# A change to a kernel

A Trainium2 kernel in raw Bass. Each change is traced through the code before it is run; then its result is given, and at the end why.

## The inputs

From the reference program:

~~~python
D_MODEL = 1024
BATCH = 1
SEQ = 512
DEPTH = 2
CHUNK = 64
N_MIXERS = 2
N_A = (DEPTH + 1) // 2
N_B = DEPTH // 2
N_HEADS_A = 16
HEAD_DIM_A = D_MODEL // N_HEADS_A
Q_BLOCK = 128
D_RNN = D_MODEL
N_BLOCKS_B = 8
BLOCK_B = D_RNN // N_BLOCKS_B
CONV_B = 4
LRU_C = 8.0
D_FF = 2816
CONV_F = 3
D_PLE = 256
LN_EPS = 1e-5
ALPHA = (2.0 * DEPTH) ** 0.25
BETA = (8.0 * DEPTH) ** -0.25
kernel_name = "fox_rglru_deepnorm_convffn_hybrid"
~~~

The reference program's inputs, by name, type and shape:

~~~text
x: float32 [1, 512, 1024]
p: float32 [2, 1, 512, 256]
a_w_in: float32 [1, 1024, 3088]
a_b_f: float32 [1, 16]
a_w_out: float32 [1, 1024, 1024]
b_w_in: float32 [1, 1024, 2048]
b_conv_w: float32 [1, 4, 1024]
b_conv_b: float32 [1, 1024]
b_w_a: float32 [1, 8, 128, 128]
b_b_a: float32 [1, 8, 128]
b_w_i: float32 [1, 8, 128, 128]
b_b_i: float32 [1, 8, 128]
b_lam: float32 [1, 1024]
b_w_out: float32 [1, 1024, 1024]
f_w_up: float32 [2, 1024, 5632]
f_conv_w: float32 [2, 3, 5632]
f_conv_b: float32 [2, 5632]
f_w_down: float32 [2, 2816, 1024]
ln1_g: float32 [2, 1024]
ln1_b: float32 [2, 1024]
ln2_g: float32 [2, 1024]
ln2_b: float32 [2, 1024]
ple_w: float32 [2, 256, 1024]
ple_gate_w: float32 [2, 1024, 1024]
ple_gate_b: float32 [2, 1024]
~~~

## The kernel

This version passes the check below. Parts that the changes do not touch are left out, as marked.

~~~python
from contextlib import ExitStack
import concourse.bass as bass
from concourse import mybir
F32 = mybir.dt.float32
F32R = mybir.dt.float32r
BF16 = mybir.dt.bfloat16
ALU = mybir.AluOpType
ACT = mybir.ActivationFunctionType
AX_X = mybir.AxisListType.X
P = 128
SEQ = 512
D_MODEL = 1024
# ... lines 13 to 15 left out
D_FF = 2816
D_PLE = 256
CONV_F = 3
CONV_B = 4
LN_EPS = 1e-5
ALPHA = (2.0 * DEPTH) ** 0.25
KT = D_MODEL // P
FT = D_FF // P
PAIRS = HEADS // 2
PLE_TILES = D_PLE // P
QT = SEQ // P
UNIT = KT * P
ROW = SEQ * 4
PRE = 8
# ... lines 30 to 37 stand in the diff
PIECES = 4
WARM_UP = 11
SUM_AT = 5
TURN_AT = 2
# ... lines 42 to 57 left out
COLS = {}
def _columns():
    at = 0
    for layer in range(DEPTH):
# ... lines 62 to 66 left out
        COLS[name] = at
        at += n
    return at
N_COLS = _columns()
class Phase:
# ... lines 72 to 87 left out
    def done(self, i, r):
        return i * len(self.slots) + (self.first + r + 1 + SLOTS)
def plan():
    ring, apart = [3, 0, 1, 2], [7, 4, 5, 6]
    want = [("qkv", [0, 1, 2], PAIRS)]
    for layer in range(DEPTH):
# ... lines 94 to 99 left out
    phases, first, filled = {}, 0, [0] * SLOTS
    last_split, last_used = [-SLOTS] * SLOTS, [-SLOTS] * SLOTS
    for name, slots, iters in want:
# ... lines 103 to 105 left out
        before, at = list(filled), first
# ... lines 107 to 115 left out
        phases[name] = Phase(slots, iters, first, before, split_lead, used_lead, split_first, used_first, own)
# ... lines 117 to 120 left out
def fold_before(r):
    last = [n for n in range(r) if fold_stage(n) == fold_stage(r)]
    return last[-1] if last else None
def hybrid_trunk_kernel(nc, xT, pT, w_square, w_down, w_forget, b_forget, w_lru, columns, outT):
    phases = plan()
    with ExitStack() as ctx:
        def sem(name):
            return ctx.enter_context(nc.semaphore(name))
# ... lines 129 to 132 left out
        def place(name, shape, dt, where=None):
            n = 4 if dt != BF16 else 2
            for k in shape[1:]:
                n *= k
            n = (n + 63) // 64 * 64
            where = at if where is None else where
            t = nc.alloc_sbuf_tensor_at(name, shape, dt, offset=where[0])
            where[0] += n
            assert where[0] <= start + size, name
            return t
# ... lines 143 to 160 left out
        tmp = place("tmp", [P, 4, SEQ], F32)
# ... lines 162 to 165 left out
        shared = at[0]
        assert x_hi_at % ROW == 0 and tmp_at % ROW == 0 and shared % ROW == 0
        small = [shared + 2 * FT * SEQ * 4]
        cols = place("cols", [P, N_COLS], F32, small)
# ... lines 170 to 179 stand in the diff
        in_hi = place("in_hi", [P, KT, SEQ], F32R, a)
        in_lo = place("in_lo", [P, KT, SEQ], F32R, a)
        b = list(a)
        a = [shared]
# ... lines 184 to 215 left out
        banks = [ctx.enter_context(nc.psum_tensor(f"bank{n}", [P, SEQ], F32)) for n in range(8)]
        rows_dram = nc.dram_tensor("norm_rows", (DEPTH, 32, P), F32, kind="Internal").ap()
        c_dram = nc.dram_tensor("forget_rows", (HEADS, 2, SEQ), F32, kind="Internal").ap()
        unit_loaded = [sem(f"unit_loaded{s}") for s in range(SLOTS)]
        fold_loaded = [sem(f"fold_loaded{s}") for s in range(FOLD_STAGES)]
# ... lines 221 to 227 stand in the diff
        fg_w_loaded, fg_b_loaded, cols_loaded = sem("fg_w_loaded"), sem("fg_b_loaded"), sem("cols_loaded")
        fg_padded, pick_set, first_high = sem("fg_padded"), sem("pick_set"), sem("first_high")
        consts_set, warm_set = sem("consts_set"), sem("warm_set")
        x_hi_ready, x_lo_ready = sem("x_hi_ready"), sem("x_lo_ready")
        mix_hi_ready, mix_lo_ready = sem("mix_hi_ready"), sem("mix_lo_ready")
        fg_done, fg_chan, fg_turned, fg_abs, fg_exp, fg_steps, fg_summed, fg_rows = (
            sem(n) for n in ("fg_done", "fg_chan", "fg_turned", "fg_abs", "fg_exp", "fg_steps", "fg_summed",
                             "fg_rows"))
        fg_stored, row_loaded = sem("fg_stored"), sem("row_loaded")
        q_read, q_ready, kv_read, k_ready = sem("q_read"), sem("q_ready"), sem("kv_read"), sem("k_ready")
        vt_done, vt_read = sem("vt_done"), sem("vt_read")
        s_done, max_ready, exp_ready, probs_ready = (sem("s_done"), sem("max_ready"), sem("exp_ready"),
                                                     sem("probs_ready"))
        pt_done, pt_read, pv_done = sem("pt_done"), sem("pt_read"), sem("pv_done")
        o_read = sem("o_read")
        tile_read = {n: sem(f"{n}_read") for n in phases if n not in ("qkv", "rgx", "rgg")}
        flat_done, flat_read, flat_stored, rows_loaded = (
            sem(n) for n in ("flat_done", "flat_read", "flat_stored", "rows_loaded"))
        block_turned, x_tok_ready = sem("block_turned"), sem("x_tok_ready")
        sum_done, var_ready, dev_ready, norm_ready, turn_done, ln_hi, ln_lo, x_back = (
            sem(n) for n in ("sum_done", "var_ready", "dev_ready", "norm_ready", "turn_done", "ln_hi", "ln_lo",
                             "x_back"))
        conv_first, conv_done, gelu_done, h_ready, h_hi_ready, h_lo_ready = (
            sem(n) for n in ("conv_first", "conv_done", "gelu_done", "h_ready", "h_hi_ready", "h_lo_ready"))
        p_loaded, p_hi_ready, p_lo_ready, gated, emb_added = (
            sem(n) for n in ("p_loaded", "p_hi_ready", "p_lo_ready", "gated", "emb_added"))
        lru_w_loaded = sem("lru_w_loaded")
        lam_exp, lam_abs = sem("lam_exp"), sem("lam_abs")
        rg_first, rg_conv, rg_gates, rg_sig, rg_input, rg_sqrt, rg_state, rg_gelu, rg_y = (
            sem(n) for n in ("rg_first", "rg_conv", "rg_gates", "rg_sig", "rg_input", "rg_sqrt", "rg_state",
                             "rg_gelu", "rg_y"))
        emb_done = sem("emb_done")
        last_part, stored = sem("last_part"), sem("stored")
# ... lines 261 to 265 left out
        def four(bank):
            return bank[:].rearrange("p (a n) -> p a n", a=4)
        def block_of(tile, t, half):
            return tile[:, 4 * half:4 * half + 4, t * P:(t + 1) * P]
        def part_of(part):
            return slice(part * SEQ // 2, (part + 1) * SEQ // 2)
# ... lines 272 to 279 left out
        def pair_of(unit):
            return unit.rearrange("p (a b n) -> p a b n", a=4, b=2)
        def fold_fills(layer, r):
# ... lines 283 to 292 stand in the diff
        def _(sp):
            for n in range(3):
                sp.dma_start(x[:, 2 * n:2 * n + 2, :], xT[:, 2 * n:2 * n + 2, :]).then_inc(x_loaded[n], 16)
# ... lines 296 to 307 left out
            def down_loads(layer, ph):
                for r in range(FOLD_UNITS):
                    last = fold_before(r)
                    if r < SLOTS:
                        sp.wait_ge(unit_split, ph.stage_free(0, r))
                    elif last is not None:
                        sp.wait_ge(unit_split, ph.done(0, last))
                    else:
                        sp.wait_ge(unit_used, phases[f"up{layer}"].done(2 * FT // 4 - 1, 3))
                    half = 1 - r % 2 if r < FOLD else r % 2
                    sp.dma_start(staged(r).rearrange("p (a n) -> p a n", a=4),
                                 down_unit(layer, half, r % FOLD // 2)).then_inc(fold_loaded[fold_stage(r)], 16)
                for r in range(FOLD_UNITS, len(ph.slots)):
                    s, n = ph.slots[r], r - FOLD_UNITS
                    last = [m for m in range(FOLD_UNITS) if fold_stage(m) == s][-1] if n < SLOTS else r - SLOTS
                    sp.wait_ge(unit_split, ph.done(0, last))
# ... lines 324 to 327 left out
            for name, ph in phases.items():
# ... lines 329 to 332 left out
                for i in rounds(sp, ph):
                    for r, place_at in enumerate(ph.slots):
# ... lines 335 to 338 left out
                        to = stage[:, s, :]
                        if name.startswith("out"):
# ... lines 341 to 343 left out
                            to = to.rearrange("p (a n) -> p a n", a=4)
# ... lines 345 to 366 left out
            for part in range(2):
                sp.wait_ge(emb_added, 2 * KT + part)
                to = part_of(part)
# ... lines 370 to 372 left out
        def _(pool):
# ... lines 374 to 390 left out
            for ph in phases.values():
                for i in rounds(pool, ph):
                    for r, place_at in enumerate(ph.slots):
# ... lines 394 to 408 left out
                        for c in range(0, UNIT, UNIT // PIECES):
                            to = slice(c, c + UNIT // PIECES)
# ... lines 411 to 414 left out
        def _(pe):
# ... lines 416 to 643 left out
            def square_phase(name, n, at_banks, late_turns, bank_free, early=0):
# ... lines 645 to 660 left out
                def finished(mm):
                    mm.then_inc(unit_used, 1)
# ... lines 663 to 692 left out
            def up_phase(layer):
                name, n = f"up{layer}", 2 * layer
# ... lines 695 to 697 left out
                with pe.Fori(1, ph.iters) as i:
                    for r in range(4):
                        pe.wait_ge(tile_read[name], i * 4 + (r - 3))
                        whole_tile(ph, i, r, r, x_hi, x_lo)
            def fold_product(layer, step, r, part, pos, bank, first, last):
                at = phases[f"down{layer}"].slots[r] % SLOTS
# ... lines 704 to 710 stand in the diff
                    mm = pe.matmul(out, m_lo, high, start=False, stop=last, skip_group_check=True)
                return mm
            def fold_phase(layer):
                ph = phases[f"down{layer}"]
# ... lines 715 to 721 stand in the diff
                    if last:
                        mm.then_inc(product_done, 1)
                    if first:
                        pe.wait_ge(tile_read[f"up{layer}"], 2 * FT - 2)
                    fold_product(layer, i, 2 * i + 1, 1, 2, 0, first, last).then_inc(unit_used, 1)
# ... lines 727 to 739 stand in the diff
                    mm = fold_product(layer, step, r + 1, 0, 0, 2, first, last)
# ... lines 741 to 747 stand in the diff
                r = FOLD_UNITS + half * (REST // 2) + k // 2
                return token_three(ln_bank(2 * layer + 1, t, half), ph.slots[r], k % 2, h_hi[:, k, t * P:(t + 1) * P],
                                   h_lo[:, k, t * P:(t + 1) * P], k == 0, k == REST - 1)
            def down_phase(layer, n):
                ph = phases[f"down{layer}"]
                fold_phase(layer)
# ... lines 754 to 770 stand in the diff
                            turn_tile(n, *beside[t, k])
                        if t == 0 and k % 2 == 0:
                            unit_ready(ph, 0, FOLD_UNITS + REST // 2 + k // 2)
                        mm = down_step(layer, 1, t, k)
                        if t == QT - 1 and k % 2 == 1:
                            mm.then_inc(unit_used, 1)
                    if t < QT - 1:
                        mm.then_inc(sum_done, 1)
            def ple_tile(layer, m):
# ... lines 780 to 786 left out
                else:
                    pe.wait_ge(tile_read[f"ple{layer}"], m - 3)
# ... lines 789 to 792 left out
                mm.then_inc(emb_done if c < 3 else unit_used, 1)
# ... lines 794 to 806 left out
            def gate_phase(layer, n):
                name = f"gate{layer}"
                square_phase(name, n, [banks[b] for b in GATE_BANK], {},
                             lambda r: pe.wait_ge(tile_read[f"ple{layer}"], 5 + r))
                for r in range(4, 8):
                    pe.wait_ge(tile_read[name], r - 3)
# ... lines 813 to 819 left out
            def last_tile(ph, r):
                unit_ready(ph, 0, r)
                pe.wait_ge(x_back, low_of(1, QT - 1, 1))
                for part, bank in enumerate(LAST_BANK):
                    to = part_of(part)
# ... lines 825 to 882 left out
        def _(dve):
# ... lines 884 to 1014 left out
            def normalise(j, h):
# ... lines 1016 to 1023 left out
                dve.sem_inc(probs_ready, 1)
            def mixed(j):
# ... lines 1026 to 1030 left out
                dve.sem_inc(mix_lo_ready, 1)
                dve.sem_inc(o_read, 1)
            dve.sem_inc(o_read, 1)
# ... lines 1034 to 1036 left out
            dve.tensor_tensor(c_rows[:, 1, :], banks[7][0:HEADS, :], c_rows[:, 0, :].bitcast(F32),
                              ALU.subtract).then_inc(fg_rows, 1)
# ... lines 1039 to 1054 left out
            def conv_part(layer, i, half, part):
                r = half * 2 + part
                c = (i * 4 + r) * (CONV_F + 1) + COLS["conv", layer]
                t = tmp[:, r, :]
                dve.wait_ge(conv_first, layer * 2 * FT + i * 4 + (half * 2 + (2 - part)))
                dve.scalar_tensor_tensor(t[:, 1:SEQ], banks[r][:, 0:SEQ - 1], cols[:, c + 1:c + 2],
                                         t[:, 1:SEQ], ALU.mult, ALU.add)
# ... lines 1062 to 1084 stand in the diff
                dve.drain()
                dve.tensor_tensor(side[:, 1, :], side[:, 0, :], side[:, 6, :], ALU.subtract)
                dve.tensor_tensor(side[:, 3, :], side[:, 5, :], side[:, 6, :], ALU.subtract)
                dve.drain()
                dve.scalar_tensor_tensor(side[:, 4, :], side[:, 3, :], -1.0, side[:, 0, :], ALU.mult, ALU.subtract)
                dve.drain()
                dve.scalar_tensor_tensor(side[:, 6, :], side[:, 4, :], -1.0, side[:, 2, :], ALU.mult, ALU.subtract)
                dve.drain()
                dve.sem_inc(fold_sides_ready, 1)
            def conv_ffn(layer):
                for i in range(FT // 2 - 1):
                    for half in range(2):
                        conv_part(layer, i, half, 1)
                        conv_part(layer, i, half, 0)
                        gated_part(layer, i, half)
                        if i >= PRE:
# ... lines 1101 to 1106 stand in the diff
                h_low(layer, FT // 2 - 1, 0)
            def first_sums(layer, i):
                dve.wait_ge(fold_loaded[fold_stage(2 * i)], fold_fills(layer, 2 * i))
                unit = pair_of(staged(2 * i))
                dve.tensor_tensor(unit[:, :, 0, :], unit[:, :, 0, :], unit[:, :, 1, :], ALU.add)\
                    .then_inc(fold_summed, 1)
            def second_sums(layer, i):
                r = FOLD + 2 * i
# ... lines 1115 to 1117 left out
                dve.tensor_tensor(near[:, :, 0, :], near[:, :, 0, :], far[:, :, 0, :], ALU.add)
                dve.drain()
                dve.tensor_tensor(far[:, :, 0, :], near[:, :, 0, :], near[:, :, 1, :], ALU.add)
                dve.drain()
# ... lines 1122 to 1129 stand in the diff
                dve.wait_ge(fold_high, layer * FOLD_UNITS + r + 1)
                s = ph.slots[r] % SLOTS
                if r < FOLD and r % 2 == 0:
                    lo, hi, of = (pair_of(u)[:, :, 0, :] for u in (w_lo[:, s, :], w_hi[:, s, :], staged(r)))
# ... lines 1134 to 1141 stand in the diff
                return dve.tensor_tensor(to, to, of, op)
            def fold_down(layer):
                ph, last = phases[f"down{layer}"], FT // 2 - 1
# ... lines 1145 to 1151 stand in the diff
                        second_sums(layer, 0)
                    unit_low(layer, 2 * i)
                    unit_low(layer, 2 * i + 1)
                    if i == 2:
                        conv_part(layer, last, 1, 1)
                    if i == 3:
# ... lines 1158 to 1214 stand in the diff
                dve.drain()
                dve.scalar_tensor_tensor(lam4[:, 5, :], l2, 8.0, lz, ALU.mult, ALU.add)
                dve.drain()
                dve.tensor_scalar(lz, lam4[:, 5, :], -2.0, None, ALU.mult).then_inc(lam_abs, 1)
            def embed(layer):
                for k in range(PLE_TILES):
                    dve.wait_ge(p_hi_ready, layer * 2 + k + 1)
                    dve.tensor_tensor(p_lo[:, k, :], p_in[:, k, :], p_hi[:, k, :].bitcast(F32),
                                      ALU.subtract).then_inc(p_lo_ready, 1)
            def gate(layer):
# ... lines 1225 to 1230 left out
                with dve.Fori(0, 2) as i:
                    for r in range(4):
# ... lines 1233 to 1239 left out
                        dve.tensor_tensor(one(in_lo, m), gate_bank, one(in_hi, m).bitcast(F32),
                                          ALU.subtract).then_inc(x_lo_ready, 1)
                        dve.drain()
            def gated_out(m, bank, to, count):
                dve.wait_ge(gated, count)
                dve.tensor_tensor(banks[bank][:, to], banks[bank][:, to], emb[:, m, to], ALU.mult)
                dve.drain()
                dve.tensor_tensor(x[:, m, to], banks[bank][:, to], x[:, m, to], ALU.add).then_inc(emb_added, 1)
                dve.drain()
                dve.sem_inc(tile_read["gate1"], 1)
            def rest_of_layer(layer):
                layer_norm(2 * layer, layer)
# ... lines 1252 to 1262 stand in the diff
                dve.wait_ge(rg_first, m + 1)
                for lag in range(1, CONV_B):
                    dve.scalar_tensor_tensor(conv_x[:, m % 4, lag:SEQ], banks[m % 2][:, 0:SEQ - lag],
                                             cols[:, c + CONV_B - 1 - lag:c + CONV_B - lag],
                                             conv_x[:, m % 4, lag:SEQ], ALU.mult, ALU.add)
                    dve.drain()
                dve.sem_inc(rg_conv, 1)
            def rg_gated_input(m):
                dve.wait_ge(rg_sig, m + 1)
                dve.tensor_tensor(drive[:, m % 2, :], banks[3 + 2 * (m % 2)][:], conv_x[:, m % 4, :],
                                  ALU.mult).then_inc(rg_input, 1)
# ... lines 1274 to 1282 left out
            def rg_output(m):
                dve.wait_ge(rg_gelu, m + 1)
                dve.wait_ge(rg_state, m + 1)
                dve.tensor_tensor(banks[m][:], state[:, m, :], banks[m][:], ALU.mult).then_inc(rg_y, 1)
            def rg_low(m):
                dve.wait_ge(mix_hi_ready, m + 1 + KT)
                dve.tensor_tensor(mix_lo[:, m, :], banks[m][:], mix_hi[:, m, :].bitcast(F32),
                                  ALU.subtract).then_inc(mix_lo_ready, 1)
# ... lines 1291 to 1319 left out
        def _(act):
# ... lines 1321 to 1381 left out
            def values(j, turned):
# ... lines 1383 to 1385 left out
                act.copy(v_chan[:], banks[VALUE_BANK if turned else 5][:]).then_inc(kv_read, 1)
            def token_values(j):
                act.wait_ge(vt_done, j + 1)
                act.copy(v_tok[:].rearrange("p t c -> p (t c)"), banks[7][:]).then_inc(vt_read, 1)
            def exponentials(j, h, weighed):
                if weighed:
                    act.wait_ge(pt_done, j * 6 - (3 - h * 3))
                for n, (t, (bank, c)) in enumerate(((3, (2, 0)), (2, (3, 0)), (0, (3, 384)), (1, (4, 0)))):
# ... lines 1394 to 1398 left out
                    act.sem_inc(exp_ready, 1)
            def turned_probs(j, h, weighed):
                for step, (bank, a0, w) in enumerate(((5, 0, 512), (6, 512, 384), (5, 896, 384))):
                    act.wait_ge(pt_done, j * 6 + (h * 3 + step + 1))
                    if step == 0 and weighed:
                        act.wait_ge(pv_done, j)
                    act.copy(probs_t[:, h, a0:a0 + w], banks[bank][:, 0:w]).then_inc(pt_read, 1)
# ... lines 1406 to 1420 left out
            act.sem_inc(pt_read, 1)
            act.sem_inc(exp_ready, 1)
# ... lines 1423 to 1425 left out
            attend(0, 1, True, True)
            with act.Fori(2, PAIRS) as j:
                attend(j - 1, j, True, False)
# ... lines 1429 to 1435 stand in the diff
                    act.activation(tmp[:, r, :], banks[r][:], ACT.Identity, bias=cols[:, c + 3:c + 4],
                                   scale=cols[:, c + 2:c + 3]).then_inc(conv_first, 1)
            def conv_gelu(layer, i, half):
                act.wait_ge(conv_done, i * 4 + (layer * 2 * FT + half * 2 + 1))
                act.activation(tmp[:, half * 2 + 1, :], tmp[:, half * 2 + 1, :],
# ... lines 1441 to 1456 stand in the diff
                    act.wait_ge(fold_summed, layer * 2 * PRE + PRE + (r - FOLD) // 2 + 1)
                elif r % 2 == 0:
                    act.wait_ge(fold_summed, layer * 2 * PRE + r // 2 + 1)
                else:
                    act.wait_ge(fold_loaded[fold_stage(r)], fold_fills(layer, r))
                act.wait_ge(unit_used, ph.slot_free(0, r))
                s = ph.slots[r] % SLOTS
                if r < FOLD and r % 2 == 0:
                    act.copy(pair_of(w_hi[:, s, :])[:, :, 0, :], pair_of(staged(r))[:, :, 0, :])\
                        .then_inc(fold_high, 1)
# ... lines 1467 to 1481 stand in the diff
                        conv_own(layer, last, 1)
                    if i == 3:
                        conv_gelu(layer, last, 1)
# ... lines 1485 to 1498 stand in the diff
                if m % 4 < 3:
                    act.wait_ge(emb_done, layer * 6 + m // 4 * 3 + m % 4 + 1)
                else:
                    act.wait_ge(unit_used, phases[f"ple{layer}"].done(0, m // 4))
                act.copy(emb[:, m, :], banks[GATE_BANK[m % 4]][:]).then_inc(tile_read[f"ple{layer}"], 1)
            def gate(layer):
                name = f"gate{layer}"
                for m in range(KT):
                    gate_bank = banks[GATE_BANK[m % 4]][:]
                    c = COLS["gate_b", layer] + m
                    if layer == DEPTH - 1 and m == KT - 1:
                        act.wait_ge(last_part, 1)
                        gate_bank = banks[LAST_BANK[0]][:, part_of(0)]
                        act.activation(gate_bank, gate_bank, ACT.Sigmoid, bias=cols[:, c:c + 1]).then_inc(gated, 1)
                        gate_bank = banks[LAST_BANK[1]][:, part_of(1)]
                    act.wait_ge(unit_used, phases[name].done(0, m))
                    act.activation(gate_bank, gate_bank, ACT.Sigmoid, bias=cols[:, c:c + 1]).then_inc(gated, 1)
                    if layer < DEPTH - 1:
                        act.wait_ge(emb_added, m + 1)
                        act.copy(in_hi[:, m, :], gate_bank).then_inc(x_hi_ready, 1)
                        act.wait_ge(x_lo_ready, KT + m + 1)
                        act.copy(x[:, m, :], gate_bank).then_inc(tile_read[name], 1)
# ... lines 1521 to 1557 left out
                    for half in range(2):
                        channel_rows(n, layer, t, half)
            def rest_of_layer(layer):
# ... lines 1561 to 1569 stand in the diff
            act.wait_ge(lam_abs, 2)
            def rg_conv_first(m):
                c = m * (CONV_B + 1) + COLS["rg_conv"]
                act.wait_ge(unit_used, phases["rgx"].done(0, m))
                if m >= 4:
                    act.wait_ge(rg_input, m - 3)
                act.activation(conv_x[:, m % 4, :], banks[m % 2][:], ACT.Identity,
                               bias=cols[:, c + CONV_B:c + CONV_B + 1],
                               scale=cols[:, c + CONV_B - 1:c + CONV_B]).then_inc(rg_first, 1)
            def rg_sigmoids(m):
                c = COLS["rg_ba"] + m
# ... lines 1581 to 1586 left out
                act.sem_inc(rg_sig, 1)
# ... lines 1588 to 1597 left out
            def rg_gelu_of(m):
                act.wait_ge(unit_used, phases["rgg"].done(0, m))
                act.activation(banks[m][:], banks[m][:], ACT.Gelu_apprx_tanh).then_inc(rg_gelu, 1)
            def rg_high(m):
                act.wait_ge(rg_y, m + 1)
                act.copy(mix_hi[:, m, :], banks[m][:]).then_inc(mix_hi_ready, 1)
# ... lines 1604 to 1627 left out
def kernel(**inputs):
# ... lines 1629 to 1635 left out
    def rest(layer):
        up = _tiles(g["f_w_up"][layer])
# ... lines 1638 to 1646 left out
    for layer in range(DEPTH):
# ... lines 1648 to 1673 left out
~~~

## The check

Each version is built for the chip and then run in the instruction-level simulator with its race detector on. The run must end, and the outputs must be finite and agree with the reference within bounds. A version can fail by a data race, a semaphore race, a deadlock, NaN or inf, wrong values, a read of memory that it has not written, or a refusal by the build. The simulator fills memory that was never written with NaN and refuses most reads of bytes that still belong to an earlier tile. The race detector takes semaphore waits and drains, with what follows from them, as order. Queue order serves between TensorE's matmuls and transposes, except in the row-tile case below; on another engine it does not order a compute instruction's write after an earlier compute instruction's read, whatever the distance. It also counts as data races, when nothing orders them, two engines on one PSUM bank and 32-partition quadrant, reads included; two matmuls from different row tiles of one tiling mode into one bank and quadrant; and two Pool instructions in which different Q7 cores both read or both write the same 16 partitions, the cores being counted from each operand's start partition. A wait on an engine's compute instruction covers its earlier compute instructions. Most reads of SBUF or PSUM bytes last written under another tensor's name are refused, padding included.

## Change 1, to the kernel above

~~~diff
--- before.py
+++ after.py
@@ -30,8 +30,7 @@
 FOLD = 2 * PRE
 REST = FT - FOLD
 FOLD_UNITS = 4 * PRE
-JIT = 3
-SIDE = 4 * 256
+JIT = 4
 FOLD_STAGES = 6
 SLOTS = 4
 QUAD = 32
@@ -170,10 +169,16 @@
         lam4 = place("lam4", [P, 6, KT], F32, small)
         a, b = [shared], [x_hi_at + PLE_TILES * ROW]
         folded = place("folded", [P, PRE, 7, SEQ // 2], F32, a)
+        side_lo = place("side_lo", [P, PRE, 7, SEQ // 2], F32R, [shared])
         h_hi = place("h_hi", [P, REST, SEQ], F32R, a)
+        h_raw = place("h_raw", [P, REST, SEQ], F32, list(a))
         h_lo = place("h_lo", [P, REST, SEQ], F32R, a)
-        side_hi = [place(f"side_hi{n}", [P, 4, SEQ // 2], F32R, b if n else a) for n in range(JIT)]
-        side_lo = [place(f"side_lo{n}", [P, 4, SEQ // 2], F32R, b if n else a) for n in range(JIT)]
+        first_hi = place("first_hi", [P, 7, SEQ // 2], F32R, a)
+        side_hi = [place(f"side_hi{n}", [P, 4, SEQ // 2], F32R, b) for n in range(JIT)]
+        kept_b = [tmp[:, n, :] for n in range(2)]
+        kept_d = [tmp[:, 2 + n, :] for n in range(2)]
+        kept_e = place("kept_e", [P, 2, SEQ], F32, b)
+        kept_e = [kept_e[:, n, :] for n in range(2)]
         stage_far = place("stage_far", [P, FOLD_STAGES - SLOTS, UNIT], F32, b)
         assert a[0] <= shared + 2 * FT * ROW and b[0] <= mix_lo_at + KT * ROW
         a = [shared]
@@ -221,7 +226,8 @@
         fold_summed, fold_high, side_high, side_ready = (
             sem(n) for n in ("fold_summed", "fold_high", "side_high", "side_ready"))
         fold_sides_ready = sem("fold_sides_ready")
-        product_done, bank_folded = sem("product_done"), sem("bank_folded")
+        product_done, bank_kept, bank_folded, kept_read = (
+            sem(n) for n in ("product_done", "bank_kept", "bank_folded", "kept_read"))
         unit_split = sem("unit_split")
         unit_used = sem("unit_used")
         x_loaded = [sem(f"x_loaded{n}") for n in range(KT // 2)]
@@ -283,10 +289,18 @@
             s = fold_stage(r)
             each = [fold_stage(n) for n in range(FOLD_UNITS)]
             return 16 * (layer * each.count(s) + each[:r + 1].count(s))
-        def side_of(step):
-            return folded[:, step % PRE, 0:3, :] if step < PRE else folded[:, step % PRE, 3:7, :]
-        def side_part(tile, step):
-            return tile[step % JIT][:, 0:3 if step < PRE else 4, :]
+        def side_of(tile, step):
+            return tile[:, step % PRE, 0:3, :] if step < PRE else tile[:, step % PRE, 3:7, :]
+        def side_slot(step):
+            return step - 1 if step < PRE else step - 2
+        def side_place(step):
+            if step % PRE == 0:
+                return 1 + step // PRE
+            return step + 2 if step < PRE else step + 1
+        def high_of(step):
+            if step % PRE == 0:
+                return first_hi[:, 0:3, :] if step < PRE else first_hi[:, 3:7, :]
+            return side_hi[side_slot(step) % JIT][:, 0:3 if step < PRE else 4, :]
         def one(t, m):
             return t[:, m, :] if isinstance(m, int) else t[:, bass.ds(m, 1), :].rearrange("p a n -> p (a n)")
         @block.sync
@@ -704,7 +718,7 @@
                 high, low = pair_of(w_hi[:, at, :])[:, :, part, :], pair_of(w_lo[:, at, :])[:, :, part, :]
                 for tau in range(2):
                     to = slice(tau * P, (tau + 1) * P)
-                    m_hi, m_lo = side_hi[step % JIT][:, pos, to], side_lo[step % JIT][:, pos, to]
+                    m_hi, m_lo = high_of(step)[:, pos, to], side_of(side_lo, step)[:, pos, to]
                     out = four(banks[bank + tau])
                     pe.matmul(out, m_hi, high, start=first, stop=False, skip_group_check=True)
                     pe.matmul(out, m_hi, low, start=False, stop=False, skip_group_check=True)
@@ -715,7 +729,7 @@
                 for i in range(PRE):
                     first, last = i == 0, i == PRE - 1
                     unit_ready(ph, 0, 2 * i)
-                    pe.wait_ge(side_ready, layer * 2 * PRE + i + 1)
+                    pe.wait_ge(side_ready, layer * 2 * PRE + side_place(i))
                     fold_product(layer, i, 2 * i, 0, 1, 6, first, last).then_inc(unit_used, 1)
                     unit_ready(ph, 0, 2 * i + 1)
                     mm = fold_product(layer, i, 2 * i + 1, 0, 0, 4, first, last)
@@ -727,13 +741,17 @@
                 for i in range(PRE):
                     first, last, step, r = i == 0, i == PRE - 1, PRE + i, FOLD + 2 * i
                     unit_ready(ph, 0, r)
-                    pe.wait_ge(side_ready, layer * 2 * PRE + step + 1)
+                    pe.wait_ge(side_ready, layer * 2 * PRE + side_place(step))
                     if first:
-                        pe.wait_ge(bank_folded, layer * 6 + 2)
-                    mm = fold_product(layer, step, r, 0, 1, 4, False, last)
-                    if last:
-                        mm.then_inc(product_done, 1)
-                    fold_product(layer, step, r, 1, 2, 6, False, last).then_inc(unit_used, 1)
+                        pe.wait_ge(bank_kept, layer * 3 + 1)
+                        fold_product(layer, step, r, 1, 2, 6, False, last)
+                        pe.wait_ge(bank_kept, layer * 3 + 2)
+                        fold_product(layer, step, r, 0, 1, 4, False, last).then_inc(unit_used, 1)
+                    else:
+                        mm = fold_product(layer, step, r, 0, 1, 4, False, last)
+                        if last:
+                            mm.then_inc(product_done, 1)
+                        fold_product(layer, step, r, 1, 2, 6, False, last).then_inc(unit_used, 1)
                     unit_ready(ph, 0, r + 1)
                     if first:
                         pe.wait_ge(tile_read[f"up{layer}"], 2 * FT)
@@ -741,7 +759,7 @@
                     if last:
                         mm.then_inc(product_done, 1)
                     if first:
-                        pe.wait_ge(bank_folded, layer * 6 + 3)
+                        pe.wait_ge(bank_kept, layer * 3 + 3)
                     fold_product(layer, step, r + 1, 1, 3, 0, first, last).then_inc(unit_used, 1)
             def down_step(layer, half, t, k):
                 ph = phases[f"down{layer}"]
@@ -754,17 +772,17 @@
                 for k in range(REST):
                     if k % 2 == 0:
                         unit_ready(ph, 0, FOLD_UNITS + k // 2)
-                    pe.wait_ge(h_lo_ready, layer * FT + 2 + FOLD + k + 1)
+                    pe.wait_ge(h_lo_ready, layer * REST + k + 1)
                     for t in range(QT):
-                        if k == 0 and t % 2 == 0:
-                            pe.wait_ge(bank_folded, layer * 6 + 4 + t // 2)
+                        if k == 0 and t < 3:
+                            pe.wait_ge(bank_folded, layer * 4 + t + 1)
                         mm = down_step(layer, 0, t, k)
                         if k == REST - 1 and t < QT - 1:
                             mm.then_inc(sum_done, 1)
                     if k % 2 == 1:
                         mm.then_inc(unit_used, 1)
                 beside = {(2, 2): (0, 0), (2, 4): (0, 1)}
-                pe.wait_ge(bank_folded, layer * 6 + 6)
+                pe.wait_ge(bank_folded, layer * 4 + 4)
                 for t in range(QT):
                     for k in range(REST):
                         if (t, k) in beside:
@@ -1062,23 +1080,23 @@
                 dve.drain()
                 dve.scalar_tensor_tensor(t[:, 2:SEQ], banks[r][:, 0:SEQ - 2], cols[:, c:c + 1],
                                          t[:, 2:SEQ], ALU.mult, ALU.add).then_inc(conv_done, 1)
+                if part == 0:
+                    dve.wait_ge(conv_done, layer * 2 * FT + i * 4 + (half * 2 + 2))
+                    dve.sem_inc(tile_read[f"up{layer}"], 2)
             def gated_part(layer, i, half):
-                n = layer * FT + i * 2 + (half + 1)
-                dve.wait_ge(conv_done, layer * 2 * FT + i * 4 + (half * 2 + 2))
-                dve.sem_inc(tile_read[f"up{layer}"], 2)
-                dve.wait_ge(gelu_done, n)
+                dve.wait_ge(gelu_done, layer * FT + i * 2 + (half + 1))
                 if i < PRE:
                     to = folded[:, i, 0:7:6, :] if half == 0 else folded[:, i, 2:6:3, :]
                     dve.tensor_tensor(to, tmp[:, half * 2, :].rearrange("p (a n) -> p a n", a=2),
                                       tmp[:, half * 2 + 1, :].rearrange("p (a n) -> p a n", a=2),
-                                      ALU.mult).then_inc(h_lo_ready, 1)
+                                      ALU.mult).then_inc(h_ready, 1)
                 else:
-                    dve.tensor_tensor(tmp[:, half * 2, :], tmp[:, half * 2, :], tmp[:, half * 2 + 1, :],
+                    dve.tensor_tensor(h_raw[:, i * 2 + half - FOLD, :], tmp[:, half * 2, :], tmp[:, half * 2 + 1, :],
                                       ALU.mult).then_inc(h_ready, 1)
             def h_low(layer, i, half):
                 k = (i - PRE) * 2 + half
                 dve.wait_ge(h_hi_ready, layer * REST + k + 1)
-                dve.tensor_tensor(h_lo[:, k, :], tmp[:, half * 2, :], h_hi[:, k, :].bitcast(F32), ALU.subtract)\
+                dve.tensor_tensor(h_lo[:, k, :], h_raw[:, k, :], h_hi[:, k, :].bitcast(F32), ALU.subtract)\
                     .then_inc(h_lo_ready, 1)
             def fold_sides(i):
                 side = folded[:, i, :, :]
@@ -1101,6 +1119,13 @@
                             h_low(layer, i, half)
                     if i < PRE:
                         fold_sides(i)
+                    if i == 2:
+                        side_low(layer, 0)
+                        side_low(layer, PRE)
+                    if layer == 0 and i == 4:
+                        decay_magnitudes()
+                    if layer == 0 and i == 6:
+                        decay_rates()
                 conv_part(layer, FT // 2 - 1, 0, 1)
                 conv_part(layer, FT // 2 - 1, 0, 0)
                 gated_part(layer, FT // 2 - 1, 0)
@@ -1122,8 +1147,8 @@
                 dve.tensor_tensor(far[:, :, 1, :], far[:, :, 0, :], far[:, :, 1, :], ALU.add)\
                     .then_inc(fold_summed, 1)
             def side_low(layer, step):
-                dve.wait_ge(side_high, layer * 2 * PRE + step + 1)
-                dve.tensor_tensor(side_part(side_lo, step), side_of(step), side_part(side_hi, step).bitcast(F32),
+                dve.wait_ge(side_high, layer * 2 * PRE + side_place(step))
+                dve.tensor_tensor(side_of(side_lo, step), side_of(folded, step), high_of(step).bitcast(F32),
                                   ALU.subtract).then_inc(side_ready, 1)
             def unit_low(layer, r):
                 ph = phases[f"down{layer}"]
@@ -1134,8 +1159,8 @@
                 else:
                     lo, hi, of = w_lo[:, s, :], w_hi[:, s, :], staged(r)
                 dve.tensor_tensor(lo, of, hi.bitcast(F32), ALU.subtract).then_inc(unit_split, 1)
-            def block_fold(t, half, bank, scaled, plus):
-                to, of = block_of(x, t, half), four(banks[bank])
+            def block_fold(t, half, tile, scaled, plus):
+                to, of = block_of(x, t, half), four(tile)
                 op = ALU.add if plus else ALU.subtract
                 if scaled:
                     return dve.scalar_tensor_tensor(to, to, ALPHA, of, ALU.mult, op)
@@ -1145,7 +1170,8 @@
                 first_sums(layer, 0)
                 dve.wait_ge(unit_split, phases[f"up{layer}"].done(last, 3))
                 for i in range(PRE):
-                    side_low(layer, i)
+                    if i:
+                        side_low(layer, i)
                     if i + 1 < PRE:
                         first_sums(layer, i + 1)
                     else:
@@ -1158,57 +1184,51 @@
                         conv_part(layer, last, 1, 0)
                     if i == 4:
                         gated_part(layer, last, 1)
-                    if i == 5:
-                        h_low(layer, last, 1)
                 for i in range(PRE):
                     r = FOLD + 2 * i
-                    side_low(layer, PRE + i)
+                    if i:
+                        side_low(layer, PRE + i)
                     unit_low(layer, r)
                     if i + 1 < PRE:
                         second_sums(layer, i + 1)
                     unit_low(layer, r + 1)
-                    if i == 0:
-                        dve.wait_ge(unit_used, ph.done(0, FOLD - 2))
-                        for tau in range(2):
-                            folded_in = block_fold(2 + tau, 1, 6 + tau, True, False)
-                        folded_in.then_inc(bank_folded, 1)
-                        dve.wait_ge(product_done, layer * 3 + 1)
-                        for tau in range(2):
-                            folded_in = block_fold(tau, 0, 4 + tau, True, True)
-                        folded_in.then_inc(bank_folded, 1)
-                        dve.drain()
-                        dve.wait_ge(unit_used, ph.done(0, FOLD - 1))
-                        for tau in range(2):
-                            folded_in = block_fold(tau, 0, tau, False, True)
-                        folded_in.then_inc(bank_folded, 1)
                 dve.wait_ge(product_done, layer * 3 + 2)
                 for tau in range(2):
-                    block_fold(2 + tau, 0, 4 + tau, True, True)
-                    block_fold(2 + tau, 1, 4 + tau, False, False)
-                    folded_in = block_fold(tau, 1, 4 + tau, True, False)
-                folded_in.then_inc(bank_folded, 1)
+                    block_fold(2 + tau, 0, banks[4 + tau], True, True)
+                    block_fold(2 + tau, 1, banks[4 + tau], True, False)
+                    block_fold(tau, 1, banks[4 + tau], True, False).then_inc(bank_folded, 1)
                 dve.drain()
                 dve.wait_ge(unit_used, ph.done(0, FOLD_UNITS - 2))
                 for tau in range(2):
-                    folded_in = block_fold(2 + tau, 0, 6 + tau, False, True)
+                    folded_in = block_fold(2 + tau, 0, banks[6 + tau], False, True)
                 folded_in.then_inc(bank_folded, 1)
                 dve.wait_ge(product_done, layer * 3 + 3)
                 for tau in range(2):
-                    block_fold(2 + tau, 1, 2 + tau, False, False)
-                    block_fold(tau, 1, 2 + tau, False, False)
+                    block_fold(2 + tau, 1, banks[2 + tau], False, False)
+                    block_fold(tau, 1, banks[2 + tau], False, False)
                 dve.drain()
                 dve.wait_ge(unit_used, ph.done(0, FOLD_UNITS - 1))
                 for tau in range(2):
-                    folded_in = block_fold(tau, 1, tau, False, False)
+                    folded_in = block_fold(tau, 1, banks[tau], False, False)
                 folded_in.then_inc(bank_folded, 1)
-                dve.drain()
+                h_low(layer, last, 1)
+                dve.wait_ge(bank_kept, layer * 3 + 3)
+                for tau in range(2):
+                    block_fold(tau, 0, kept_b[tau], True, True)
+                    block_fold(2 + tau, 1, kept_e[tau], False, False)
+                dve.drain()
+                for tau in range(2):
+                    kept = block_fold(tau, 0, kept_d[tau], False, True)
+                kept.then_inc(kept_read, 1)
+                dve.drain()
+            def decay_magnitudes():
+                c = COLS["rg_lam"]
+                dve.wait_ge(cols_loaded, 16)
+                dve.tensor_scalar(lam4[:, 0, :], cols[:, c:c + KT], -1.0, None, ALU.mult)
+                dve.drain()
+                dve.tensor_tensor(lam4[:, 1, :], lam4[:, 0, :], cols[:, c:c + KT], ALU.max).then_inc(lam_abs, 1)
             def decay_rates():
                 lz, le, l0, l1, l2 = (lam4[:, n, :] for n in range(5))
-                c = COLS["rg_lam"]
-                dve.wait_ge(cols_loaded, 16)
-                dve.tensor_scalar(lz, cols[:, c:c + KT], -1.0, None, ALU.mult)
-                dve.drain()
-                dve.tensor_tensor(le, lz, cols[:, c:c + KT], ALU.max).then_inc(lam_abs, 1)
                 dve.wait_ge(lam_exp, 1)
                 log1p_twice(l0, le, l1, l1, l2)
                 dve.tensor_scalar(lz, lz, 0.0, 4.0, ALU.max, ALU.mult)
@@ -1252,11 +1272,9 @@
                 conv_ffn(layer)
                 fold_down(layer)
                 embed(layer)
-                if layer == 0:
-                    decay_rates()
                 layer_norm(2 * layer + 1, layer)
                 gate(layer)
-            dve.sem_inc(h_lo_ready, 2)
+            dve.sem_inc(h_ready, 2)
             rest_of_layer(0)
             def rg_convolve(m):
                 c = m * (CONV_B + 1) + COLS["rg_conv"]
@@ -1429,7 +1447,7 @@
             attend(PAIRS - 1, None, False, False)
             def conv_own(layer, i, half):
                 act.wait_ge(unit_used, phases[f"up{layer}"].done(i, half * 2 + 1))
-                act.wait_ge(h_lo_ready, i * 2 + (layer * FT + half + 1))
+                act.wait_ge(h_ready, i * 2 + (layer * FT + half + 1))
                 for part in (1, 0):
                     r = half * 2 + part
                     c = (i * 4 + r) * (CONV_F + 1) + COLS["conv", layer]
@@ -1441,16 +1459,20 @@
                                ACT.Gelu_apprx_tanh).then_inc(gelu_done, 1)
             def h_high(layer, i, half):
                 k = (i - PRE) * 2 + half
-                act.wait_ge(h_ready, layer * REST + k + 1)
-                act.copy(h_hi[:, k, :], tmp[:, half * 2, :]).then_inc(h_hi_ready, 1)
+                act.wait_ge(h_ready, layer * FT + 2 + FOLD + k + 1)
+                act.copy(h_hi[:, k, :], h_raw[:, k, :]).then_inc(h_hi_ready, 1)
             def side_top(layer, step):
                 ph = phases[f"down{layer}"]
-                if step >= JIT:
-                    act.wait_ge(unit_used, ph.done(0, 2 * (step - JIT) + 1))
-                elif step:
-                    act.wait_ge(unit_used, phases[f"up{layer}"].done(FT // 2 - 1, 3))
+                if step % PRE:
+                    before = [n for n in range(step) if n % PRE and side_slot(n) == side_slot(step) - JIT]
+                    act.wait_ge(unit_used, ph.done(0, 2 * before[0] + 1) if before else
+                                phases[f"up{layer}"].done(FT // 2 - 1, 3))
                 act.wait_ge(fold_sides_ready, layer * PRE + step % PRE + 1)
-                act.copy(side_part(side_hi, step), side_of(step)).then_inc(side_high, 1)
+                act.copy(high_of(step), side_of(folded, step)).then_inc(side_high, 1)
+            def keep(bank, kept):
+                for tau in range(2):
+                    copied = act.copy(kept[tau], banks[bank + tau][:])
+                copied.then_inc(bank_kept, 1)
             def unit_top(layer, r):
                 ph = phases[f"down{layer}"]
                 if r >= FOLD:
@@ -1467,15 +1489,22 @@
                 else:
                     act.copy(w_hi[:, s, :], staged(r)).then_inc(fold_high, 1)
             def conv_ffn(layer):
-                last = FT // 2 - 1
+                ph, last = phases[f"down{layer}"], FT // 2 - 1
                 for i in range(FT // 2):
                     for half in range(2 if i < last else 1):
                         conv_own(layer, i, half)
                         conv_gelu(layer, i, half)
                         if i >= PRE:
                             h_high(layer, i, half)
+                    if i == 2:
+                        side_top(layer, 0)
+                        side_top(layer, PRE)
+                    if layer == 0 and i == 5:
+                        act.wait_ge(lam_abs, 1)
+                        act.activation(lam4[:, 1, :], lam4[:, 1, :], ACT.Exp, scale=-1.0).then_inc(lam_exp, 1)
                 for i in range(PRE):
-                    side_top(layer, i)
+                    if i:
+                        side_top(layer, i)
                     unit_top(layer, 2 * i)
                     unit_top(layer, 2 * i + 1)
                     if i == 0:
@@ -1485,14 +1514,23 @@
                     if i == 5:
                         h_high(layer, last, 1)
                 for i in range(PRE):
-                    side_top(layer, PRE + i)
+                    if i:
+                        side_top(layer, PRE + i)
+                    if i == 1:
+                        act.wait_ge(unit_used, ph.done(0, FOLD - 2))
+                        keep(6, kept_e)
                     unit_top(layer, FOLD + 2 * i)
+                    if i == 1:
+                        act.wait_ge(product_done, layer * 3 + 1)
+                        keep(4, kept_b)
+                        act.wait_ge(unit_used, ph.done(0, FOLD - 1))
+                        keep(0, kept_d)
                     unit_top(layer, FOLD + 2 * i + 1)
             def embedding_input(layer):
                 act.wait_ge(unit_used, phases[f"up{layer}"].done(2 * FT // 4 - 1, 3))
-                act.wait_ge(h_lo_ready, layer * FT + 2 + FT)
                 act.dma_start(p_in[:], pT[layer]).then_inc(p_loaded, 16)
                 act.wait_ge(p_loaded, 16 * (layer + 1))
+                act.wait_ge(kept_read, layer + 1)
                 for k in range(PLE_TILES):
                     act.copy(p_hi[:, k, :], p_in[:, k, :]).then_inc(p_hi_ready, 1)
             def embedding(layer, m):
@@ -1561,9 +1599,6 @@
                 layer_norm_in(2 * layer, layer)
                 conv_ffn(layer)
                 embedding_input(layer)
-                if layer == 0:
-                    act.wait_ge(lam_abs, 1)
-                    act.activation(lam4[:, 1, :], lam4[:, 1, :], ACT.Exp, scale=-1.0).then_inc(lam_exp, 1)
                 layer_norm_out(2 * layer + 1, layer)
                 gate(layer)
             rest_of_layer(0)
~~~

### Trace

1. Hunks in order.
- Constants: JIT 3→4, SIDE dropped.
- Placement: `side_lo` over `folded`, `h_raw` over `h_lo`, `first_hi` in a, four `side_hi` and `kept_e` in b; `kept_b`/`kept_d` are rows of `tmp`.
- Semaphores `bank_kept`, `kept_read`.
- Helpers `side_of`, `side_slot`, `side_place`, `high_of`.
- PE: side operands, `side_ready` counts, first second-half step reordered, `bank_kept` waits, `h_lo_ready` and `bank_folded` counts.
- DVE: `tile_read` inside `conv_part`, products to `h_raw`, `side_low(0)`/`side_low(PRE)` and decay work moved into the conv loop, block folds moved late, `h_low(last,1)` moved.
- `h_ready` takes the initial 2.
- ACT: `conv_own`, `h_high`, `side_top`, `keep`, the Exp moved, `embedding_input` waits `kept_read`.

2. Space. Region a: `folded` 8·7·256·4 = 57344; `h_hi` 6·2048 = 12288; `h_lo` 12288; `first_hi` 7168. The sum is 89088 against 2·22·2048 = 90112, so 1024 remain. `h_raw` uses `list(a)` and ends where `h_lo` ends. Region b: 4096 + 4·4096 + 4096 + 8192 = 32768 past `x_hi_at`. The former end was 28672. The bound is `mix_lo_at + KT * ROW`. With `mix_lo` 16384 past `x_hi`, as distinct arrays of KT rows would need, it is met exactly and `<=` allows it. The placement of `mix_lo` is left out.

3. Side order. `side_place`: 0→1, 8→2, 1..7→3..9, 9..15→10..16. ACT issues `side_top` 0 and 8 after i=2, then 1..7, then 9..15; DVE issues `side_low` in the same order. The counts agree, for layer 1 plus 16.
Slots: step 5 has slot 4, whose predecessor is step 1: wait `done(0, 3)`. Step 9 has slot 7, predecessor step 4: `done(0, 9)`. Step 13: predecessor 9, `done(0, 19)`. Steps 1 to 4 wait for the up phase, whose operands lay there. Unit 2·step+1 is the last that reads a side in either half, so each reuse follows its PE reads.

4. Does `side_lo` in `folded` destroy something still needed? Step 1 writes `[1, 0:3]`; step 9 later reads `folded[1, 3:7]`, which is disjoint. `side_low` overwrites exactly the range it reads, elementwise, after `side_high` says ACT has read it; `fold_sides` ends in `dve.drain()`, so DVE's own earlier reads are past. PE reads only `side_lo` names, wholly written. In layer 1 `gated_part` writes slots 0, 6, 2, 5 as `folded`, and `fold_sides` writes the others before reading them. Layer 0's PE reads were covered by `product_done` 3 and `unit_used` on DVE.

5. `first_hi` is written by ACT at i=2, earlier than anything formerly there. Nothing else printed in a overlaps it, and ACT has by then waited on up matmuls and `fold_sides_ready`, which come after the preceding phase. PE holds it until step 8; nothing in the layer rewrites it.

6. `h_ready`: initial 2, plus FT per layer. `conv_own(i, half)` needs 2i+half−1 products, so the same half of the previous trip is finished: for i=1, half=0, product 0. That protects `tmp`, now that `h_high` and `h_low` no longer read it. `h_high` for k=0 needs 2+16+1 = 19, the seventeenth product. `h_low` waits `h_hi_ready` and rewrites `h_raw[k]` in place as `h_lo[k]`. PE waits `layer * REST + k + 1`, and six increments come per layer. The moved k=5 `h_low` comes after `bank_folded` 4 and needs no later PE work, so no circle forms.

7. `tile_read` rises in `conv_part` after both parts' `conv_done`: at i=3 for the last half. PE's waits 2·FT−2 and 2·FT still follow the bank reads.

8. Keeping banks: can ACT and PE wait on each other? At second-half i=0 ACT makes units 16 and 17. At i=1: `side_top(9)` needs unit 9; `keep(6)` needs `done(0, 14)`; unit 18 needs slot 14 free and `second_sums(1)`, which DVE issues after `unit_low(16)`; `keep(4)` needs `product_done` 1; `keep(0)` needs unit 15. All of these are first-half PE work or DVE work that does not wait on PE's second half. PE then gets 1 before bank 6, 2 before bank 4, 3 before bank 0. Unit 17 comes before the keeps on ACT, so PE does not starve before its wait for 3. Closed: no circle.

9. PSUM conflicts. `keep(6)` may run while PE works in 4 and 0; banks differ. `keep(4)` follows `product_done`, after which PE writes 0/1 only. `keep(0)` follows unit 15 while PE may write 6, 4, 2. DVE's reads of 4/5 follow `product_done` 2, hence the keeps. The first second-half step puts `unit_used` after both products that read unit 16.

10. Values. Old: (τ,0) = αx + B + D; (2+τ,1) = αx − E − bank4 − bank2; (2+τ,0) = αx + bank4 + bank6; (τ,1) = αx − bank4 − bank2 − bank0. New: bank4 now scales (2+τ,1), `kept_e` is subtracted unscaled, `kept_b` scales (τ,0), `kept_d` is added after a drain. Each block is scaled once. Second-half products still use `start=False` in 4 and 6, so they accumulate onto the kept sums as formerly. Between the bank2 fold and the `kept_e` fold stands a drain.

11. `bank_folded` gives 1 and 2 for τ=0,1, then 3, then 4. PE waits t+1 for t=0,1,2 and 4 before the second half. The old waits place t=0,1 in banks 4,5 and t=2,3 in 6,7. The order within the first pair is in `ln_bank`, which is left out; 4+t fits.

12. Kept storage. ACT writes `tmp` rows 0 to 3 after waiting in `h_high(last, 1)` for the last product, so DVE's reads of `tmp` are past. `kept_e` lies in b after the up phase. `kept[tau]` and `kept_e[:, n, :]` are [P, 512] F32, which `four` splits; the comprehension evaluates before the name is rebound. DVE reads after `bank_kept` 3 and drains before its next phase; ACT waits `kept_read` before `p_hi`. The load of `p_in` no longer waits for DVE. Its address is left out, but b starts `PLE_TILES * ROW` past `x_hi_at`, exactly `p_in`'s size, while `p_hi` with `p_lo` fit `tmp`'s four rows. The load still waits for the up phase. No printed line shows a conflict.

13. Decay: DVE i=4 sets `lam_abs` 1; ACT i=5 runs Exp; DVE i=6 waits `lam_exp`, finishing at `lam_abs` 2. ACT at i=5 needs only DVE's i=4 and i=5 work. `lam4[0]` is drained before use.

14. Operands: ACT copies PSUM to SBUF in fp32, DVE folds take SBUF pairs from partition 0. The Trainium skill's PSUM page has ScalarE reading PSUM at any dtype, and the bank × quadrant rule was met in step 9.

15. Weighing: no printed line yields a fault. The riskiest access is ACT's copy of banks 4/5 into `tmp` beside PE's resumed accumulation; `pe.wait_ge(bank_kept, layer * 3 + 2)` closes it, and ACT's wait for `kept_read` closes its reuse. Residual doubt lies in hidden placements (`p_in`, `ln_bank`, `mix_lo`). The forecast is a pass.

Verdict before the run: it passes the check (chance of passing: 80 in 100).

### Result

The version passed the check. It also gave the right result on a Trainium2 chip.

## Why change 1 passed

A near version failed with a data race:

~~~text
PsumBankConflict: PSUM bank conflict (core 0): PE WRITE(bank5) and the earlier DVE READ(bank5) both use PSUM bank 5, partitions 0-31, and nothing orders them: the earlier instruction is DVE instruction #587 and engine PE is only synchronized with DVE instructions through #584.
[cut]
~~~

From that version to this one:

~~~diff
--- before.py
+++ after.py
@@ -775,6 +775,6 @@
                     pe.wait_ge(h_lo_ready, layer * REST + k + 1)
                     for t in range(QT):
-                        if k == 0 and t % 2 == 0:
-                            pe.wait_ge(bank_folded, layer * 4 + (t + 1 if t < 2 else 3))
+                        if k == 0 and t < 3:
+                            pe.wait_ge(bank_folded, layer * 4 + t + 1)
                         mm = down_step(layer, 0, t, k)
                         if k == REST - 1 and t < QT - 1:
~~~

The place most easily broken is PE's restart in banks 4 and 5. In `fold_down`, each `tau` has three `block_fold` reads of `banks[4 + tau]`, and the third carries `.then_inc(bank_folded, 1)`: count 1 frees bank 4, count 2 frees bank 5, 3 frees banks 6/7, 4 frees banks 0 to 3. PE must therefore have waited for a bank's count, or a later one, before its first write to that bank. `if k == 0 and t < 3` with `layer * 4 + t + 1` does so; t=3 follows the wait for 3.

The near version waited only at even t: 1 at t=0, 3 at t=2. So t=1 wrote with only count 1 known. The message says this: PE's write to bank 5 against DVE read #587, PE synchronized through #584. The gap of three is one `tau` group, so #584 is likely the third fold of tau=0 and #587 that of tau=1.

The deciding rule is the PSUM page's: two engines may not touch one bank and 32-partition quadrant at once, reads included, and the chip does not arbitrate. In the kernel before the change one increment followed all six folds, so a wait at t=0 covered both banks. This version passed the simulator and gave the right result on a chip.

The trace in hindsight. The forecast was right. Step 11 decided it: "PE waits t+1 for t=0,1,2" pairs each wait with its increment. It rested on `ln_bank`, which is left out; the near version's message naming bank 5 fits "4+t".

Step 9 is false where it says "after which PE writes 0/1 only": once `bank_kept` reaches `layer * 3 + 1`, PE also writes banks 6 and 7 before the wait for `layer * 3 + 2`. Bank 4 stays safe.

Step 2's place for `mix_lo`, step 8's "slot 14 free" and step 12's places for `p_in`, `p_hi` and `p_lo` rested on left-out lines. The passing run settles those doubts for the checker. Step 15 named the `bank_kept` copies riskiest; no run shown breaks those.

To carry over. When one semaphore increment over several PSUM banks is split into one per bank, check that the consumer waits for the matching count before its first write to each bank, not only at every second tile.
